# A change to a kernel

A Trainium2 kernel in Tile. Each change is traced through the code before it is run; then its result is given, and at the end why.

## The inputs

From the reference program:

~~~python
D_MODEL = 2048
BATCH = 1
SEQ = 128
DEPTH = 2
DEC_BATCH = 1
DEC_SEQ = 512
PAST_LEN = 256
GRID_W = 64
HEAD_DIM = 128
Q_BLOCK = 128
WINDOW = 128
ROPE_THETA = 10000.0
EPS = 1e-6
NEG_INF = -1e30
N_EVEN = (DEPTH + 1) // 2
N_ODD = DEPTH // 2
MIX_W = D_MODEL
HALF_W = MIX_W // 2
A_HEADS = HALF_W // HEAD_DIM
A_KV = A_HEADS // 4
A_GROUP = A_HEADS // A_KV
A_W = A_HEADS * HEAD_DIM
A_KV_W = A_KV * HEAD_DIM
B_W = HALF_W
C_HEADS = HALF_W // (2 * HEAD_DIM)
C_V_DIM = 2 * HEAD_DIM
C_QK_W = 2 * C_HEADS * HEAD_DIM
C_W = C_HEADS * C_V_DIM
D_HEADS = HALF_W // HEAD_DIM
D_KV = D_HEADS // 4
D_GROUP = D_HEADS // D_KV
D_W = D_HEADS * HEAD_DIM
D_KV_W = D_KV * HEAD_DIM
EVEN_SPLIT = (A_W, A_KV_W, A_KV_W, A_W, B_W, B_W, B_W, B_W)
ODD_SPLIT = (C_QK_W, C_QK_W, C_W, C_W, D_W, D_KV_W, D_KV_W, D_W)
EVEN_IN = sum(EVEN_SPLIT)
ODD_IN = sum(ODD_SPLIT)
kernel_name = 'hybrid_diffusion_prefix_trunk_step'
~~~

The reference program's inputs, by name, type and shape:

~~~text
x_prompt: float32 [1, 128, 2048]
x_sample: float32 [1, 512, 2048]
cache_a_k: float32 [1, 1, 2, 256, 128]
cache_a_v: float32 [1, 1, 2, 256, 128]
cache_c_k: float32 [1, 1, 2, 4, 256, 128]
cache_c_v: float32 [1, 1, 4, 256, 256]
cache_d_k: float32 [1, 1, 2, 256, 128]
cache_d_v: float32 [1, 1, 2, 256, 128]
c: float32 [1, 2048]
c_ctx: float32 [2048]
norm_g: float32 [2, 2048]
ada_w: float32 [2, 2048, 6144]
ada_b: float32 [2, 6144]
ev_w_in: float32 [1, 2048, 6656]
ev_w_out: float32 [1, 2048, 2048]
a_q_norm: float32 [1, 128]
a_k_norm: float32 [1, 128]
a_sink: float32 [1, 8]
b_conv: float32 [1, 3, 1024]
od_w_in: float32 [1, 2048, 6656]
od_w_out: float32 [1, 2048, 2048]
c_q_norm: float32 [1, 128]
c_k_norm: float32 [1, 128]
c_lambda: float32 [1, 4, 128]
c_out_norm: float32 [1, 256]
d_q_norm: float32 [1, 128]
d_k_norm: float32 [1, 128]
~~~

## The kernel

This version passes the check below. Parts that the changes do not touch are left out, as marked.

~~~python
import math
from contextlib import ExitStack
import ml_dtypes
import numpy as np
import concourse.bass as bass
import concourse.tile as tile
from concourse import mybir
from concourse._compat import with_exitstack
F32 = mybir.dt.float32
F32R = mybir.dt.float32r
BF16 = mybir.dt.bfloat16
AF = mybir.ActivationFunctionType
# ... lines 13 to 16 left out
P = 128
D = 2048
KT = D // P
NS = 512
NP = 128
NT = NS + NP
HALF = NT // 2
# ... lines 24 to 31 left out
OD = {n: o for n, o in zip(("cq", "ck", "cv", "cg", "dq", "dk", "dv", "dg"),
                           (0, 1024, 2048, 3072, 4096, 5120, 5376, 5632))}
P_BUFS = 4
W_BUFS = 4
TRANS = [0, 3, 4, 5]
GRACE = 3
RAW_AHEAD = 5
SPLIT_AHEAD = 3
# ... lines 40 to 46 stand in the diff
    V, A, PE, G = nc.vector, nc.scalar, nc.tensor, nc.gpsimd
    const = ctx.enter_context(tc.tile_pool(name="const", bufs=1))
    hpool = ctx.enter_context(tc.tile_pool(name="h", bufs=1))
    wpool = ctx.enter_context(tc.tile_pool(name="w", bufs=W_BUFS))
    small = ctx.enter_context(tc.tile_pool(name="small", bufs=4))
    dram = ctx.enter_context(tc.tile_pool(name="scratch", bufs=1, space=DRAM))
    pproj = ctx.enter_context(tc.tile_pool(name="pproj", bufs=1, space=PSUM))
    pS = ctx.enter_context(tc.tile_pool(name="pS", bufs=1, space=PSUM))
# ... lines 55 to 57 left out
    def load_rows(dst, name):
        nc.sync.dma_start(dst, I[name][0].partition_broadcast(P))
    pools = {}
    def open_pool(name):
        pools[name] = tc.tile_pool(name=name, bufs=1, reuse_waits="tile")
        pools["cur"] = pools[name].__enter__()
# ... lines 64 to 73 left out
    rows_a = wpool.tile([P, P], F32, tag="raw", name="rows_a")
    def x_load(b):
        src = I["x_sample"][0, b * P:(b + 1) * P, :] if b < 4 else I["x_prompt"][0]
        ts = []
        for g in range(2):
            ts.append(hpool.tile([P, 1024], F32, tag=f"h{15 - 2 * b - g}", name="xb"))
# ... lines 80 to 87 left out
    rows_b = wpool.tile([P, P], F32, tag="raw", name="rows_b")
# ... lines 89 to 96 left out
    th = wpool.tile([32, P], F32, tag="raw", name="th")
    A.activation(th, rows_a[0:32, :], AF.Tanh, scale=0.5)
    V.scalar_tensor_tensor(out=rows_a[0:32, :], in0=th, scalar=1.0, in1=rows_a[0:32, :],
                           op0=ALU.add, op1=ALU.mult)
# ... lines 101 to 129 left out
    def ada_on_pe(l, cb, h=0, n=4, spare=()):
        acc, m, wd = psT(), 2 if spare else 32 // n, n * P
        order, ws = list(range(KT)), []
# ... lines 133 to 159 left out
    def ada_on_dve(blocks, tags, parts=1, tie=lambda: None):
        wt, wd = tags[2:5], 512 // parts
        bufs = 3 if wt[0] == wt[1] else 1
        for l, cb in blocks:
# ... lines 164 to 196 left out
            ready.add((l, cb))
            yield
    ready = set()
    def need(l, n, fill):
        while (l, 8 + n // 4) not in ready:
            next(fill)
    def split(hi, lo, x):
        A.activation(hi, x, AF.Copy)
        V.tensor_sub(lo, x, hi)
    hs = {}
    def new_h(k):
# ... lines 208 to 216 stand in the diff
    def split_w(raw):
        wh = wpool.tile(raw.shape, F32R, tag="wh", name="wh")
        wl = wpool.tile(raw.shape, F32R, tag="wl", name="wl")
        split(wh, wl, raw)
        mark[0] = wl[:, 0, 0:1]
        return wh, wl
    HV = ((0, slice(0, HALF)), (1, slice(HALF, NT)))
    def proj_q(pp, part, qd, pos, halves=HV, alone=False, js=(0, 4)):
        wh, wl = part
        for half_i, sl in halves:
            ps = pp[half_i][:, 0:HALF]
            for j in range(*js):
                hi, lo = hs[qd * 4 + j]
                i = j - js[0]
                PE.matmul(ps, wh[:, i, :], hi[:, sl], start=(j == js[0] if alone else (pos == 0 and j == 0)), stop=False)
                PE.matmul(ps, wh[:, i, :], lo[:, sl], start=False, stop=False)
                PE.matmul(ps, wl[:, i, :], hi[:, sl], start=False, stop=(j == js[1] - 1 if alone else (pos == 3 and j == 3)))
    def new_pp(i):
        if i == 2:
            t = pS.tile([P, 1024], F32, tag="S", name="Sp")
            return t[:, 0:512], t[:, 512:1024]
        return tuple(pproj.tile([P, 512], F32, tag=f"p{h}{i}", name=f"p{h}") for h in "ab")
    prep, attn = [], []
    def advance(queue, n):
        for g in queue[:n]:
            if next(g, DONE) is DONE:
                queue.remove(g)
    def drain(queue):
        while queue:
            advance(queue, 1)
    credit, pace = [0.0], [0.0]
    def slot(fill=None, rate=0.0, steps=1.0):
        advance(prep, len(prep))
        pace[0] += steps
        while pace[0] >= 1.0:
            advance(attn, 1)
            pace[0] -= 1.0
        credit[0] += rate
        while credit[0] >= 1.0:
# ... lines 256 to 262 stand in the diff
            sums = {n: lead_pool.tile([P, NT], F32, name=f"sum{n}") for n in trans}
            held = [n for n in range(2 + len(trans)) if n not in trans]
            leads = [n for m in range(len(held) + 1) for n in trans[m:m + 1] + held[m:m + 1]]
            leads += trans[len(held) + 1:]
        else:
            leads, held, lp = list(range(min(3, len(jobs)) if make_h else 0)), [], None
        lead = len(leads)
        pps = {n: (sums[n][:, 0:HALF], sums[n][:, HALF:NT]) if n in trans
# ... lines 271 to 277 stand in the diff
            for hv in [HV[:1], HV[1:]] if by_half and pos == 0 else [HV]:
                for k in range(4 * qd + js[0], 4 * qd + js[1]):
                    make_h(k, hv) if by_half else make_h(k)
                for n in leads:
# ... lines 282 to 288 stand in the diff
                        for i, sl in HV:
                            if ui == 0:
                                A.copy(pps[n][i], pp[i][:, 0:HALF])
                            else:
                                V.tensor_add(pps[n][i], pps[n][i], pp[i][:, 0:HALF])
                        if summed:
# ... lines 295 to 301 stand in the diff
        raws, parts = {}, {}
        def run_ahead(t):
            for i in range(len(raws), min(t + RAW_AHEAD, len(quarters))):
                raws[i] = load_raw(w_ap, *quarters[i])
                j = len(parts)
                if j < t + SPLIT_AHEAD and j <= i:
                    parts[j] = split_w(raws[j])
            for j in range(len(parts), min(t + SPLIT_AHEAD, len(quarters))):
                parts[j] = split_w(raws[j])
        def begin(fn, pp):
            g = fn(pp)
            if g is not None:
                prep.append(g)
                advance(prep, 1)
        def settle():
            while pending:
                n = pending.pop(0)
                drain(prep)
# ... lines 320 to 322 left out
            drain(prep)
        pending = list(range(lead))
        if lead == len(jobs):
            def go_on():
# ... lines 327 to 339 left out
        for i in range(lead, len(jobs)):
# ... lines 341 to 362 left out
            drain(prep)
# ... lines 364 to 369 left out
    def run_pairs(cols, w_ap, mov, room, begin, part, done, tail):
# ... lines 371 to 411 left out
        ops, parts = {}, {}
        q1, z, u2, u4 = room
# ... lines 414 to 452 left out
        for i, (p, name) in enumerate(seq):
            ps, rows_ = pproj.tile([P, 512], F32, tag=f"p{'ab'[i % 2]}{i // 2 % 2}", name="pq")[:, 0:HALF], mov[MOV[name]]
            for h in range(2):
                wh, wl = parts[2 * i + h]
                for j in range(4):
                    hi, lo = rows_(4 * h + j)
# ... lines 459 to 477 left out
        s = ap.tile([P, NT], F32, tag="stg", name="stg", bufs=2)
        for i, sl in HV:
            A.copy(s[:, sl], pp[i][:, 0:HALF])
        return s
    def to_rows(src, sample):
        t = psT()
        for i, b in enumerate(range(4) if sample else (4,)):
# ... lines 485 to 488 left out
    def gate(ap, pp, dst):
        t = ap.tile([P, NT], F32, tag="stg", name="gt_t", bufs=2)
        for i, sl in HV:
            A.activation(t[:, sl], pp[i][:, 0:HALF], AF.Tanh, scale=0.5)
            V.scalar_tensor_tensor(out=dst[:, sl], in0=t[:, sl], scalar=1.0, in1=pp[i][:, 0:HALF],
                                   op0=ALU.add, op1=ALU.mult)
    def k_gen(ap, pp, tag, src, gain, new_out):
        raw = ap.tile([P, 2, P], F32, tag="ctxk", name="ctxk", bufs=1)
        nc.sync.dma_start(raw, src.rearrange("(c p) d -> p c d", p=P))
        x = stage(ap, pp)
# ... lines 499 to 505 stand in the diff
                A.activation(junk, t[:, i * P:(i + 1) * P], AF.Square, accum_out=ss[:, b:b + 1])
            if sample:
                V.tensor_mul(kg[:, 0:4, :], t.rearrange("p (b f) -> p b f", b=4),
# ... lines 509 to 511 left out
        r = small.tile([P, 5], F32, tag="r", name="r")
        V.tensor_scalar(ss, ss, 1.0 / P, EPS, ALU.mult, ALU.add)
# ... lines 514 to 516 left out
        m1 = ap.tile([P, 4, P], F32, tag="rp", name="m1", bufs=3)
        m2 = ap.tile([P, 4, P], F32, tag="rp", name="m2", bufs=3)
# ... lines 519 to 522 left out
        V.scalar_tensor_tensor(out=z[:, :, 0, :], in0=x[:, :, 1, :], scalar=-1.0, in1=sinR,
                               op0=ALU.mult, op1=ALU.mult)
# ... lines 525 to 528 left out
        drain(attn)
        hi, lo = (ap.tile([P, 896], F32R, tag=tag + t, name=tag + t) for t in "hl")
        st[tag] = (hi, lo)
# ... lines 532 to 539 left out
    def q_gen(ap, pp, tag, gain, then=None, wait=True):
        x = ap.tile([P, NT], F32, tag="stg", name="qx", bufs=2)
        sq = ap.tile([P, NT], F32, tag="stg", name="qsq", bufs=2)
        for i, sl in HV:
            A.activation(x[:, sl], pp[i][:, 0:HALF], AF.Copy, scale=gain)
            A.activation(sq[:, sl], pp[i][:, 0:HALF], AF.Square)
        sw = ap.tile([P, NS], F32, tag="rp", name="qsw", bufs=3)
        for d in range(4):
            A.copy(sw[32 * d:32 * d + 32, :], x[32 * (d ^ 1):32 * (d ^ 1) + 32, 0:NS])
        V.tensor_mul(sw, sw, sinT)
        m = ap.tile([P, NS], F32, tag="rp", name="qm", bufs=3)
# ... lines 551 to 554 left out
        for g, o in enumerate((0, 256, 384)):
            PE.matmul(ss[32 * g:32 * g + 32, 0:256], ones, sq[:, o:o + 256], start=True, stop=True,
                      tile_position=(0, 32 * g))
        sb = ap.tile([96, 256], F32, tag="qs", name="qs", bufs=1)
        A.copy(sb, ss[0:96, 0:256])
        if wait:
            yield
        t = psT()
        for j in range(2):
            PE.transpose(t[:, j * 96:(j + 1) * 96], sb[:, j * P:(j + 1) * P], ident[0:96, 0:96])
# ... lines 565 to 575 stand in the diff
        if then:
            attn.append(then())
    def ctx_v(ap, src, hi, lo, w):
        raw = ap.tile([P, 2, w], F32, tag="ctxv", name="ctxv", bufs=1)
        nc.sync.dma_start(raw, src.rearrange("(c p) d -> p c d", p=P))
        split(hi[:, 0:2, :], lo[:, 0:2, :], raw)
    def v_gen(ap, pp, src, new_out, w=P, j=0, then=None):
        x = stage(ap, pp)
        yield
        if j == 0:
            drain(attn)
            st["v"] = tuple(ap.tile([P, 7, w], F32R, tag=t, name=t) for t in ("vh", "vl"))
            ctx_v(ap, src, *st["v"], w)
        hi, lo = st["v"]
        cols = slice(j * P, (j + 1) * P)
        t = to_rows(cols_of(x), True)
        split(hi[:, 2:6, cols], lo[:, 2:6, cols], t.rearrange("p (b f) -> p b f", b=4))
# ... lines 593 to 599 left out
    def soft(ap, width, s, n, rsc, nsink=None, sink=None):
        nm = small.tile([P, 1], F32, tag="nm", name="nm")
        V.tensor_reduce(nm, s, axis=AX.X, op=ALU.max, negate=True)
# ... lines 603 to 606 left out
        p = ap.tile([P, width], F32, tag="P", name="p", bufs=P_BUFS)
# ... lines 608 to 616 left out
    def pt_group(ap, pieces):
# ... lines 618 to 621 left out
        hi = ap.tile([P, 512], F32R, tag="pth", name="pth", bufs=2)
        lo = ap.tile([P, 512], F32R, tag="ptl", name="ptl", bufs=2)
        split(hi[:, 0:n], lo[:, 0:n], t[:, 0:n])
        return hi, lo
    def scores(q, blk, k, segs, masks=()):
        s = pS.tile([P, 1024], F32, tag="S", name="S")
        bs = slice(blk * P, (blk + 1) * P)
        for dst, k0, n in segs:
            ms = [(m, o) for m, o in masks if dst <= o < dst + n]
            d, ks = s[:, dst:dst + n], slice(k0, k0 + n)
            PE.matmul(d, q[0][:, bs], k[0][:, ks], start=True, stop=False)
            PE.matmul(d, q[0][:, bs], k[1][:, ks], start=False, stop=False)
            PE.matmul(d, q[1][:, bs], k[0][:, ks], start=False, stop=not ms)
            for i, (m, o) in enumerate(ms):
                PE.matmul(s[:, o:o + P], identb, m, start=False, stop=(i == len(ms) - 1))
        return s
    PROMPT_SEGS = [(0, CTX + NS - P, 2 * P)]
    DENSE_SEGS = [(128, 0, 384), (512, 384, 384)]
    def blk_plan(blk, banded):
        if blk == 4:
            return PROMPT_SEGS, (), P, 2 * P, [6]
        if not banded:
            return DENSE_SEGS, (), 128, 896, [0, 1, 2, 3, 4, 5]
        lo_b, hi_b = max(0, blk - 1), min(3, blk + 1)
        nb = (hi_b - lo_b + 1) * P
        masks = []
        if blk > 0:
            masks.append((mask_lo, 512))
        if blk < 3:
# ... lines 651 to 659 stand in the diff
            last = len(plan(u)[4])
            for c0 in cs:
                if c0 < last:
                    pts[u, c0] = pt_group(ap, [p[:, c * P:(c + 1) * P] for c in range(c0, min(c0 + 2, last))
                                               for p in ps[u]])
        def weigh(u, cs):
            chunks = plan(u)[4]
            if u not in os:
                os[u] = psT()[:, 0:256]
            for c0 in cs:
                for i in range(c0, min(c0 + 2, len(chunks))):
                    c, js, pt = chunks[i], slice((i - c0) * 256, (i - c0) * 256 + 256), pts[u, c0]
                    PE.matmul(os[u], v[0][:, c, :], pt[0][:, js], start=(i == 0), stop=False)
                    PE.matmul(os[u], v[0][:, c, :], pt[1][:, js], start=False, stop=False)
                    PE.matmul(os[u], v[1][:, c, :], pt[0][:, js], start=False, stop=(i == len(chunks) - 1))
            if max(cs) + 2 >= len(chunks):
# ... lines 676 to 682 stand in the diff
            ps.setdefault(u, []).append(p)
        for u in range(6):
            if u >= 2 and len(plan(u - 2)[4]) > 4:
                weigh(u - 2, [4])
            if u < 5:
                score(u, 0)
            if u >= 1:
                groups(u - 1, [0, 2])
            yield
            if u < 5:
                score(u, 1)
            if u >= 1:
                weigh(u - 1, [0, 2])
                groups(u - 1, [4])
            if u < 5:
                yield
        done()
    CS = ((0, slice(0, HALF), slice(0, HALF), 0),
          (1, slice(HALF, NS), slice(0, NS - HALF), 0),
          (1, slice(NS, NT), slice(NS - HALF, HALF), 1))
# ... lines 703 to 709 left out
    gains = {n: vec[:, 154 + i:155 + i] for i, n in enumerate(("a_q_norm", "c_q_norm", "d_q_norm"))}
    gains.update({n: gain_rows[:, i, :] for i, n in enumerate(("a_k_norm", "c_k_norm", "d_k_norm"))})
# ... lines 712 to 715 left out
    fill0 = ada_on_dve(ada_rest[:N_FILL0], ("acc0", "acc1", "adaw", "adaw", "adaw", "z"))
    fill1 = ada_on_dve(ada_rest[N_FILL0:], ("acc0", "acc1", "adaw", "adaw", "adaw", "adaw"), 2,
                       lambda: mark[-1])
    ydram = [dram.tile([P, NT], F32, name=f"yd{k}") for k in range(KT)]
# ... lines 720 to 726 stand in the diff
    def y_maker(tags, width, held=()):
        def make(k):
            if k in held:
                drain(attn)
                t = y[k]
            else:
                t = pools["cur"].tile([P, width], F32, tag=tags[k % len(tags)], name="yin", bufs=4 // len(tags))[:, 0:NT]
                nc.sync.dma_start(t, ydram[k])
            hi, lo = new_h(k)
            split(hi, lo, t)
# ... lines 737 to 741 left out
    def x_block(b, ts):
        s4 = small.tile([P, 2], F32, tag="s4", name="s4")
        for g in range(4):
# ... lines 745 to 750 left out
            if g % 2 == 0:
                junk = pS.tile([P, 1024], F32, tag="S", name="sqj")
                A.activation(junk, ts[g // 2], AF.Square, accum_out=s4[:, g // 2:g // 2 + 1])
        ss = small.tile([P, 1], F32, tag="nm", name="ssx")
        V.tensor_reduce(ss, s4, axis=AX.X, op=ALU.add)
# ... lines 756 to 776 left out
    def h0_maker(k):
        x = xT[k // 4][:, k % 4, :]
        t = h_t[k % 2]
        for sl, c in TOKS:
            V.scalar_tensor_tensor(out=t[:, sl], in0=x[:, sl], scalar=gsc[0][:, k, c:c + 1], in1=rows[:, sl],
                                   op0=ALU.mult, op1=ALU.mult)
        hi, lo = new_h(k)
        for sl, c in TOKS:
            A.activation(hi[:, sl], t[:, sl], AF.Identity, bias=mod[0][:, k, c:c + 1])
            V.scalar_tensor_tensor(out=lo[:, sl], in0=t[:, sl], scalar=mod[0][:, k, c:c + 1], in1=hi[:, sl],
                                   op0=ALU.add, op1=ALU.subtract)
        if k == KT - 1:
            nc.sync.dma_start(tables, I["k_tables"])
            V.tensor_scalar(nsink, sink, -1.0, None, ALU.mult)
    def keep(ui, n, pp):
        g = {(4, 0): 0, (4, 4): 1, (5, 0): 2, (5, 4): 3}.get((ui, n))
        if g is not None:
# ... lines 794 to 798 left out
    def k_job(tag, src, gain, new_out):
        return lambda pp: k_gen(pools["cur"], pp, tag, src, gains[gain], new_out)
    def v_job(src, new_out, *a):
        return lambda pp: v_gen(pools["cur"], pp, src, new_out, *a)
# ... lines 803 to 809 stand in the diff
    def gate_job(i):
        def f(pp):
            if i - i % 2 not in gated:
                gated[i - i % 2] = y_pair(i - i % 2)
            gate(pools["cur"], pp, y[i])
# ... lines 815 to 825 stand in the diff
                    A.copy(d, o)
            def done():
# ... lines 828 to 834 stand in the diff
            ap = pools["cur"]
            if i < 8 and not load:
                drain(attn)
            if load and i % 2 == 0:
                y_pair(i)
                for k in (i, i + 1):
                    nc.sync.dma_start(y[k], ydram[k])
            t = ap.tile([P, NT], F32, tag="stg", name="gt_t", bufs=2)
            g = ap.tile([P, NT], F32, tag="rp", name="gg", bufs=3)
            for j, sl in HV:
                A.activation(t[:, sl], pp[j][:, 0:HALF], AF.Tanh, scale=0.5)
                V.scalar_tensor_tensor(out=g[:, sl], in0=t[:, sl], scalar=1.0, in1=pp[j][:, 0:HALF],
                                       op0=ALU.add, op1=ALU.mult)
            V.tensor_mul(y[i], y[i], g)
            save_y(i)
        return f
# ... lines 851 to 853 left out
        def f(pp):
            ap = pools["cur"]
            z = ap.tile([P, 644], F32, tag="z", name="z", bufs=1)
            for c in (0, 513, 514, 643):
                V.memset(z[:, c:c + 1], 0.0)
            u = st["u"]
            V.tensor_mul(z[:, 1:1 + HALF], pp[0][:, 0:HALF], u[:, 0:HALF])
            V.tensor_mul(z[:, 1 + HALF:1 + NS], pp[1][:, 0:NS - HALF], u[:, HALF:NS])
            V.tensor_mul(z[:, 515:643], pp[1][:, NS - HALF:HALF], u[:, SPLIT])
            t = ap.tile([P, 642], F32, tag="rp", name="cv", bufs=3)
            V.tensor_scalar(t, z[:, 0:642], conv_w[:, 0, i:i + 1], None, ALU.mult)
            for j in (1, 2):
                V.scalar_tensor_tensor(out=t, in0=z[:, j:j + 642], scalar=conv_w[:, j, i:i + 1], in1=t,
                                       op0=ALU.mult, op1=ALU.add)
            st["cv"] = t
        return f
    def b_job(i):
        def f(pp):
            if i % 2 == 0:
                y_pair(8 + i)
            t, d = st["cv"], y[8 + i]
            V.tensor_mul(d[:, 0:HALF], pp[0][:, 0:HALF], t[:, 0:HALF])
            V.tensor_mul(d[:, HALF:NS], pp[1][:, 0:NS - HALF], t[:, HALF:NS])
            V.tensor_mul(d[:, SPLIT], pp[1][:, NS - HALF:HALF], t[:, 514:642])
        return f
    jobs = []
# ... lines 880 to 882 left out
    for i in range(4):
        kv, h = i // 2, 2 * i
# ... lines 885 to 896 left out
    run_tiles(jobs, I["ev_w_in"][0], h0_maker, fill0, FILL0, ada_group, trans=TRANS, grace=GRACE, cut=((0, 2), (2, 4)),
              summed=keep, led=even_start, lead_in=lambda: ada_on_pe(0, 0, 0, 2))
    drain(prep)
    for _ in fill0:
# ... lines 901 to 903 left out
    W_OUT = [I["ev_w_out"][0], I["od_w_out"][0]]
    T, t1 = [], []
    def big(tag, shape=(P, NT), dtype=F32, bufs=1):
        n = 6 * HALF if tag[0] == "T" else 8 * P
        return pools["cur"].tile([P, n], dtype, tag=tag, name=tag, bufs=bufs)
    def forms(src):
# ... lines 910 to 918 left out
        for j in range(8):
# ... lines 920 to 933 left out
            t1.append(d)
            yield
    def res_load(l, n):
        st["xr", n] = pools["cur"].tile([P, NT], F32, tag="xr", name="xr", bufs=3)
        nc.sync.dma_start(st["xr", n], xdram[n] if l else x0dram[n // 4][:, n % 4 * NT:(n % 4 + 1) * NT])
    def res_sum(l, n, src, cs):
        xr = st["xr", n]
        for i, dsl, ssl, c in cs:
            V.scalar_tensor_tensor(out=xr[:, dsl], in0=src[:, ssl], scalar=hgt[l][:, n, c:c + 1],
                                   in1=xr[:, dsl], op0=ALU.mult, op1=ALU.add)
    def late_yin(k):
        t = pools["cur"].tile([P, NT], F32, tag="xr", name="yin", bufs=3)
        nc.sync.dma_start(t, ydram[k])
        split(*new_h(k), t)
    def half_of(k0, i):
        sl = HV[i][1]
        return lambda j: (hs[k0 + j][0][:, sl], hs[k0 + j][1][:, sl])
# ... lines 951 to 957 stand in the diff
            while len(raws) < min(t + 4, len(quarters)):
                raws.append(load_raw(w, *quarters[len(raws)]))
            while len(parts) < min(t + SPLIT_AHEAD, len(quarters)):
                parts.append(split_w(raws[len(parts)]))
        run_ahead(0)
        go_on()
        for n in range(3, n0):
            pp, t = new_pp((n - 3) % 2), 4 * (n - 3)
            for hv in ([HV] if n < n0 - 1 else [HV[1:], HV[:1]]):
                for qd in range(4):
                    proj_q(pp, parts[t + qd], qd, qd, hv)
                    run_ahead(min(t + qd + 1, len(quarters) - 3))
                    advance(attn, 1 if len(hv) == 2 else 2)
                    go_on()
                if len(hv) == 1 and hv[0][0]:
                    drain(attn)
                    for j in range(8):
                        hi, lo = hs[j]
                        split(hi[:, HALF:NT], lo[:, HALF:NT], t1[j])
            while n == n0 - 1 and go_on():
                pass
            drain(prep)
            g = job(n)(pp)
            if g is not None:
                prep.append(g)
                advance(prep, 1)
        run_pairs([(cols[n], cols[n + 1]) for n in range(n0, len(cols), 2)], w,
# ... lines 985 to 991 stand in the diff
                res_load(l, n)
                for i in range(2):
                    res_sum(l, n, pp[i], CS[:1] if i == 0 else CS[1:])
                yield
                finish(n)
            return f
        def later(n):
            yield
            finish(n)
        def begin(p):
            for t in range(2):
                res_load(l, n0 + 2 * p + t)
        def part(p, t, h, src):
            res_sum(l, n0 + 2 * p + t, src, CS[1:] if h else CS[:1])
        seen = set()
        def done(p, t, h, src):
            n = n0 + 2 * p + t
            part(p, t, h, src)
            if n >= KT - 2:
                last(t, h)
# ... lines 1012 to 1018 stand in the diff
            return make_y0(k)
        if k == 8:
            close("even")
            open_pool("mid")
            st["acc"] = pools["cur"].tile([P, NT], F32, name="acc")
            st["sq"] = pools["cur"].tile([P, NT], F32, name="sq")
            attn.append(forms(ydram))
        late_yin(k)
    def squares(n, sl=slice(0, NT)):
        if n == 0:
            A.activation(st["acc"], st["xr", n], AF.Square)
        else:
            A.activation(st["sq"][:, sl], st["xr", n][:, sl], AF.Square)
# ... lines 1032 to 1035 left out
    def x1_last(t, h):
        n, sl = KT - 2 + t, HV[h][1]
# ... lines 1038 to 1042 left out
        if h:
            drain(prep)
    def norm_half(n, h):
        sl = HV[h][1]
# ... lines 1047 to 1076 left out
    def h1_maker(k, hv):
# ... lines 1078 to 1090 left out
        hi, lo = hs[k]
        toks = TOKS if len(hv) == 2 else (((0, slice(0, HALF), 0, 0),), CS[1:])[hv[0][0]]
        toks = [(x[-3], x[-1]) if len(x) == 4 else x for x in toks]
        for sl, c in toks:
# ... lines 1095 to 1097 left out
        sl = slice(toks[0][0].start, toks[-1][0].stop)
# ... lines 1099 to 1101 left out
    def odd_start():
        ap = pools["cur"]
        lam4 = ap.tile([P, 4, P], F32, tag="rp", name="lam4", bufs=3)
        nc.sync.dma_start(lam4, I["c_lambda"][0].rearrange("a d -> (a d)").partition_broadcast(P)
                          .rearrange("p (a d) -> p a d", a=4))
        lp = ap.tile([P, 2, P], F32, tag="rp", name="lp", bufs=3)
        V.tensor_mul(lp, lam4[:, 0:4:2, :], lam4[:, 1:4:2, :])
        ls = small.tile([P, 2], F32, tag="ls", name="ls", bufs=1)
        V.tensor_reduce(ls, lp, axis=AX.X, op=ALU.add)
        le = small.tile([P, 2], F32, tag="le", name="le", bufs=1)
        A.activation(le, ls, AF.Exp)
        V.tensor_sub(nlam, le[:, 1:2], le[:, 0:1])
        V.tensor_scalar(nlam, nlam, -LAM_INIT, None, ALU.add)
        con = ap.tile([P, 2 * P], F32, name="con")
        st["con"] = con
        nc.sync.dma_start(con, I["c_out_norm"][0].partition_broadcast(P))
# ... lines 1118 to 1135 stand in the diff
            pp, rr, ll = zip(*maps)
            maps.clear()
            w = small.tile([P, 1], F32, tag="w", name="w")
            V.scalar_tensor_tensor(out=w, in0=ll[0], scalar=nlam, in1=rr[1], op0=ALU.mult, op1=ALU.mult)
            V.scalar_tensor_tensor(out=pp[0][:, 0:n], in0=pp[1][:, 0:n], scalar=w, in1=pp[0][:, 0:n],
                                   op0=ALU.mult, op1=ALU.add)
# ... lines 1142 to 1146 left out
        def weigh(u):
            chunks = blk_plan(u, False)[4]
            last = len(chunks) - 1
            o = psT()[:, 0:256]
            for i, c in enumerate(chunks):
                ph, pl = (x[:, (i % 4) * P:(i % 4) * P + P] for x in pts[u][i // 4])
                PE.matmul(o, ph, v[0][:, c, :], start=(i == 0), stop=False)
                PE.matmul(o, ph, v[1][:, c, :], start=False, stop=False)
                PE.matmul(o, pl, v[0][:, c, :], start=False, stop=(i == last))
# ... lines 1156 to 1162 stand in the diff
            G.tensor_tensor(rn, ssq, half[:, 0:1], op=ALU.pow)
            V.scalar_tensor_tensor(out=on, in0=on, scalar=rn, in1=st["con"], op0=ALU.mult, op1=ALU.mult)
            ons[u] = on
        def out(u):
            x = psT()
# ... lines 1168 to 1177 stand in the diff
            if u < 5:
                score(u, 0)
            if 1 <= u < 6:
                groups(u - 1)
            if u < 6:
                yield
            if u < 5:
                score(u, 1)
            if 1 <= u < 6:
                weigh(u - 1)
# ... lines 1188 to 1195 stand in the diff
        return lambda t, sl, src: (
            A.activation(st[t][:, sl], src, AF.Tanh, scale=0.5),
            V.scalar_tensor_tensor(out=g[:, sl], in0=st[t][:, sl], scalar=1.0, in1=src, op0=ALU.add, op1=ALU.mult),
            nc.gpsimd.dma_start(gdram[FRONT[n]], g) if (n in half_done) else half_done.add(n))
    half_done, outs = set(), {}
    def front_job(n):
        def f(pp):
            put = gate_out(n)
            for i, sl in HV:
                put(("sq", "acc")[i], sl, pp[i][:, 0:HALF])
# ... lines 1206 to 1209 left out
    def front_done(p, t, h, src):
        outs[t](("sq", "acc")[t], HV[h][1], src)
    def front_tail(name):
        if name == "P6":
            for g in range(3):
                t, ks = big("w8", bufs=4), range(3 * g, min(3 * g + 3, 8))
                for i, k in enumerate(ks):
                    nc.sync.dma_start(t[:, i * HALF:(i + 1) * HALF], hdram[k][:, HALF:NT])
                for i, k in enumerate(ks):
                    hi, lo = hs[k]
                    split(hi[:, HALF:NT], lo[:, HALF:NT], t[:, i * HALF:(i + 1) * HALF])
    project(I["od_w_in"][0], [(OD["cg"] + i * P) if i < 8 else OD["dg"] + (i - 8) * P for i in FRONT], N_FRONT, h1_maker,
            front_job, front_begin, None, front_done, front_tail, by_half=True)
    nc.sync.dma_start(tables, I["k_tables"])
    close("mid")
# ... lines 1225 to 1261 stand in the diff
        if k == 4:
            for _ in fill1:
                pass
            drain(attn)
# ... lines 1266 to 1272 stand in the diff
            nc.sync.dma_start(t, ydram[k])
            split(*new_h(k), t)
    def rows_out(n):
        xr = st["xr", n]
        ot = pools["cur"].tile([P, 5, P], F32, tag="ot", name="ot", bufs=2)
        A.copy(ot[:, 0:4, :], to_rows(cols_of(xr), True).rearrange("p (b f) -> p b f", b=4))
        A.copy(ot[:, 4, :], to_rows(cols_of(xr), False))
        nc.gpsimd.dma_start(O["y_sample"][0, :, n * P:(n + 1) * P].rearrange("(b p) d -> p b d", p=P), ot[:, 0:4, :])
        nc.gpsimd.dma_start(O["y_prompt"][0, :, n * P:(n + 1) * P], ot[:, 4, :])
    def rows_later(n):
        yield
        rows_out(n)
    def rows_last(t, h):
        n = KT - 2 + t
        if t:
            if h == 0:
                prep.append(rows_later(n))
            return
        if h == 0:
            st["ot"] = pools["cur"].tile([P, 5, P], F32, tag="ot", name="ot", bufs=2)
        xr, ot, tr, bs = st["xr", n], st["ot"], psT(), (2, 3, 4) if h else (0, 1)
        for i, b in enumerate(bs):
            PE.transpose(tr[:, i * P:(i + 1) * P], xr[:, b * P:(b + 1) * P], ident)
        A.copy(ot[:, bs[0]:bs[0] + 2, :], tr[:, 0:2 * P].rearrange("p (b f) -> p b f", b=2))
        nc.sync.dma_start(O["y_sample"][0, bs[0] * P:(bs[0] + 2) * P, n * P:(n + 1) * P]
                          .rearrange("(b p) d -> p b d", p=P), ot[:, bs[0]:bs[0] + 2, :])
# ... lines 1299 to 1305 stand in the diff
        "b_conv", "od_w_in", "od_w_out", "c_q_norm", "c_k_norm", "c_lambda", "c_out_norm", "d_q_norm", "d_k_norm"]
_OUTS = {"y_prompt": (1, 128, 2048), "y_sample": (1, 512, 2048),
         "new_a_k": (1, 1, 2, 128, 128), "new_a_v": (1, 1, 2, 128, 128),
         "new_c_k": (1, 1, 2, 4, 128, 128), "new_c_v": (1, 1, 4, 128, 256),
         "new_d_k": (1, 1, 2, 128, 128), "new_d_v": (1, 1, 2, 128, 128)}
def _shape_constants():
# ... lines 1312 to 1316 left out
    def cols(a, sign):
# ... lines 1318 to 1320 left out
    tables = np.concatenate([rows(np.cos(ang)), rows(np.sin(ang)), cols(np.cos(ang), 1), cols(np.sin(ang), -1)], axis=1)
    band = np.stack([np.where(j < i, -1e30, 0.0), np.where(j > i, -1e30, 0.0), np.eye(P)], axis=1)
    return {"k_ident": np.eye(P, dtype=np.float32), "k_tables": np.ascontiguousarray(tables),
            "k_band": np.ascontiguousarray(band.astype(ml_dtypes.bfloat16))}
# ... lines 1325 to 1331 stand in the diff
    for name, a in data.items():
        arrays[f"in_{name}"] = a
        I[name] = nc.dram_tensor(f"in_{name}", a.shape, mybir.dt.from_np(a.dtype), kind="ExternalInput").ap()
    for name, shape in _OUTS.items():
        O[name] = nc.dram_tensor(f"out_{name}", shape, F32, kind="ExternalOutput").ap()
    with tile.TileContext(nc) as tc:
        trunk_kernel(tc, I, O)
    r = _run(nc, [arrays], core_ids=[0])
    return tuple(r.results[0][f"out_{name}"] for name in _OUTS)
~~~

## The check

Each version is built for the chip and then run in the instruction-level simulator with its race detector on. The run must end, and the outputs must be finite and agree with the reference within bounds. A version can fail by a data race, a semaphore race, a deadlock, NaN or inf, wrong values, a read of memory that it has not written, or a refusal by the build. The simulator fills memory that was never written with NaN and refuses most reads of bytes that still belong to an earlier tile. Tile gives a tile its slot at its first write; tiles of one tag take their slots in the order in which the code first writes them, while other ready work may be reordered; a deadlock over slots is found when the kernel is built.

## Change 1, to the kernel above

~~~diff
--- before.py
+++ after.py
@@ -40,7 +40,7 @@
 N_FILL0 = 12
 FILL0 = 1.2
 FILL1 = 1.0
-FILL1_FROM = 4
+FILL1_FROM = 16
 @with_exitstack
 def trunk_kernel(ctx: ExitStack, tc: tile.TileContext, I: dict, O: dict):
     nc = tc.nc
@@ -208,9 +208,9 @@
         t = hpool.tile([P, 2, NT], F32R, tag=f"h{k}", name=f"h{k}")
         hs[k] = t[:, 0, :], t[:, 1, :]
         return hs[k]
-    def load_raw(w_ap, col, qd, js=(0, 4)):
+    def load_raw(w_ap, col, qd, js=(0, 4), queue=None):
         raw = wpool.tile([P, js[1] - js[0], P], F32, tag="raw", name="raw")
-        nc.sync.dma_start(raw, w_ap[(qd * 4 + js[0]) * P:(qd * 4 + js[1]) * P, col:col + P]
+        (queue or nc.sync).dma_start(raw, w_ap[(qd * 4 + js[0]) * P:(qd * 4 + js[1]) * P, col:col + P]
                           .rearrange("(k p) n -> p k n", p=P))
         return raw
     mark = [None]
@@ -256,7 +256,7 @@
             next(fill, None)
             credit[0] -= 1.0
     def run_tiles(jobs, w_ap, make_h, fill=None, rate=0.0, ahead=None, order=(0, 1, 2, 3), before=None,
-                  last=None, by_half=False, trans=[], grace=0, cut=None, summed=None, led=None, fill_from=0, lead_in=None, steps=lambda i: 1.0):
+                  last=None, by_half=False, trans=[], grace=0, cut=None, summed=None, led=None, fill_from=0, lead_in=None, steps=lambda i: 1.0, lead_steps=(1, 1, 1, 1)):
         if trans:
             lp = tc.tile_pool(name="lead", bufs=1, side="right")
             lead_pool = lp.__enter__()
@@ -271,7 +271,8 @@
                else new_pp(1 + held.index(n) if trans else n) for n in leads}
         units = [(pos, qd, js) for pos, qd in enumerate(order) for js in (cut if cut and pos in (0, 3) else [(0, 4)])]
         for ui, (pos, qd, js) in enumerate(units if leads else ()):
-            raws = {n: load_raw(w_ap, jobs[n][0], qd, js) for n in leads[:W_BUFS]}
+            queue = nc.gpsimd if trans and ui else None
+            raws = {n: load_raw(w_ap, jobs[n][0], qd, js, queue) for n in leads[:W_BUFS]}
             if ui == 0 and lead_in:
                 lead_in()
             parts = {n: split_w(raws[n]) for n in raws}
@@ -282,7 +283,7 @@
                     if ahead and n == leads[1] and ui + 1 < len(units):
                         ahead(*units[ui + 1][1:])
                     if n not in parts:
-                        parts[n] = split_w(load_raw(w_ap, jobs[n][0], qd, js))
+                        parts[n] = split_w(load_raw(w_ap, jobs[n][0], qd, js, nc.gpsimd if trans else None))
                     if n in trans:
                         pp = new_pp(0)
                         proj_q(pp, parts[n], qd, pos, alone=True, js=js)
@@ -295,7 +296,8 @@
                             summed(ui, n, pps[n])
                     else:
                         proj_q(pps[n], parts[n], qd, pos, hv, js=js)
-                    advance(attn, 1)
+                    for _ in range(lead_steps[pos]):
+                        advance(attn, 1)
         if led:
             led()
         quarters = [(col, qd) for col, _ in jobs[lead:] for qd in range(4)]
@@ -499,7 +501,7 @@
         yield
         ss = small.tile([P, 5], F32, tag="ss", name="ss")
         kg = ap.tile([P, 5, P], F32, tag="rp", name="kg", bufs=3)
-        junk = ap.tile([P, P], F32, tag="junk", name="junk", bufs=1)
+        junk = ap.tile([P, P * st["sets"]], F32, tag="junk", name="junk", bufs=1)[:, 0:P]
         for sample in (True, False):
             t = to_rows(cols_of(x), sample)
             for i, b in enumerate(range(4) if sample else (4,)):
@@ -565,11 +567,12 @@
         u = small.tile([P, 6], F32, tag="ss", name="u")
         V.tensor_scalar(u.rearrange("p (j g) -> p j g", j=2),
                         t[:, 0:192].rearrange("p (j g x) -> p j g x", j=2, g=3)[:, :, :, 0], P * EPS, None, ALU.add)
-        drain(attn)
-        r6 = small.tile([P, 6], F32, tag="r" + tag, name="r" + tag, bufs=1)
+        while len(attn) >= st["sets"]:
+            advance(attn, 1)
+        r6 = small.tile([P, 6], F32, tag="r" + tag, name="r" + tag, bufs=2)
         G.tensor_tensor(r6, u, half[:, 0:6], op=ALU.pow)
         r = [r6[:, c:c + 1] for c in (0, 3, 1, 4, 5)]
-        hi, lo = (ap.tile([P, NT], F32R, tag=tag + t, name=tag + t) for t in "hl")
+        hi, lo = (ap.tile([P, NT], F32R, tag=tag + t, name=tag + t, bufs=st["sets"]) for t in "hl")
         split(hi[:, 0:NS], lo[:, 0:NS], m)
         split(hi[:, SPLIT], lo[:, SPLIT], x[:, SPLIT])
         st[tag] = (hi, lo, r)
@@ -651,9 +654,9 @@
             masks.append((mask_hi, 512 + (blk + 1 - lo_b) * P))
         return ([(256, 0, CTX), (512, CTX + lo_b * P, nb)], masks, 256, 512 + nb,
                 [0, 1] + [2 + b for b in range(lo_b, hi_b + 1)])
-    def pair_gen(ap, width, k, banded, emit, done, sinks):
-        v = st["v"]
+    def pair_gen(ap, width, k, v, qs, banded, begin, emit, done, sinks):
         ps, pts, os = {}, {}, {}
+        begin()
         def plan(u):
             return blk_plan(u, banded)
         def groups(u, cs):
@@ -676,7 +679,7 @@
                 emit(u, os.pop(u))
         def score(u, j):
             segs, masks, lo, hi, _ = plan(u)
-            q = st[f"q{j}"]
+            q = qs[j]
             s = scores(q, u, k, segs, masks)
             p, rl, _ = soft(ap, width, s[:, lo:hi], hi - lo, q[2][u], *sinks[j])
             V.tensor_scalar(p[:, 0:hi - lo], p[:, 0:hi - lo], rl, None, ALU.mult)
@@ -720,7 +723,7 @@
     x0dram = [dram.tile([P, 4 * NT + 1], F32, name=f"x0d{g}") for g in range(4)]
     xdram, hdram, gdram = ([dram.tile([P, NT], F32, name=f"{n}{k}") for k in range(KT)] for n in ("xd", "hd", "gd"))
     y = [None] * KT
-    st = {}
+    st = {"sets": 1}
     def save_y(*ks):
         for k in ks:
             nc.gpsimd.dma_start(ydram[k], y[k])
@@ -803,7 +806,7 @@
     def q_job(tag, gain, then=None):
         return lambda pp: q_gen(pools["cur"], pp, tag, gains[gain], then)
     def y_pair(i):
-        t = pools["cur"].tile([P, 2, NT], F32, tag="y", name="y", bufs=2)
+        t = pools["cur"].tile([P, 2, NT], F32, tag="y", name="y", bufs=3 - st["sets"])
         y[i], y[i + 1] = t[:, 0, :], t[:, 1, :]
         return t
     gated = {}
@@ -815,11 +818,13 @@
         return f
     def pair_then(width, kk, i, banded, gated):
         def then():
-            if not banded:
-                gated[i] = gates_back(i)
-            t = gated[i] if i in gated else y_pair(i)
+            t = []
+            def begin():
+                if not banded:
+                    gated[i] = gates_back(i)
+                t.append(gated[i] if i in gated else y_pair(i))
             def emit(blk, o):
-                d, o = t[:, :, blk * P:(blk + 1) * P], o.rearrange("p (j q) -> p j q", j=2)
+                d, o = t[0][:, :, blk * P:(blk + 1) * P], o.rearrange("p (j q) -> p j q", j=2)
                 if i in gated:
                     V.tensor_mul(d, o, d)
                 else:
@@ -828,7 +833,7 @@
                 if i in gated:
                     save_y(i, i + 1)
             sinks = [(nsink[:, j:j + 1], sink[:, j:j + 1]) if banded else () for j in (i, i + 1)]
-            return pair_gen(pools["cur"], width, st[kk], banded, emit, done, sinks)
+            return pair_gen(pools["cur"], width, st[kk], st["v"], (st["q0"], st["q1"]), banded, begin, emit, done, sinks)
         return then
     def late_gate_job(i, load=False):
         def f(pp):
@@ -951,7 +956,7 @@
     def form_of(i):
         return lambda j: (T[j][:, 0, i * HALF:(i + 1) * HALF], T[j][:, 1, i * HALF:(i + 1) * HALF])
     def project(w, cols, n0, maker, job, begin, part, done, tail, **kw):
-        go_on = run_tiles([(cols[n], job(n)) for n in range(3)], w, maker, order=(0, 2, 1, 3), **kw)
+        go_on = run_tiles([(cols[n], job(n)) for n in range(3)], w, maker, **{"order": (0, 2, 1, 3), **kw})
         quarters = [(cols[n], qd) for n in range(3, n0) for qd in range(4)]
         raws, parts = [], []
         def run_ahead(t):
@@ -985,7 +990,7 @@
                   {"B11": half_of(0, 0), "T1": half_of(0, 1), "B21": half_of(8, 0), "B22": half_of(8, 1),
                    "T2": form_of(0), "T3": form_of(1), "T4": form_of(2)}, room, begin, part, done, tail)
         drain(prep)
-    def project_out(l, maker, finish, last, tail):
+    def project_out(l, maker, finish, last, tail, **kw):
         n0 = N_SINGLE[l]
         def job(n):
             def f(pp):
@@ -1012,7 +1017,7 @@
             elif n in seen:
                 prep.append(later(n))
             seen.add(n)
-        project(W_OUT[l], [n * P for n in range(KT)], n0, maker, job, begin, part, done, tail)
+        project(W_OUT[l], [n * P for n in range(KT)], n0, maker, job, begin, part, done, tail, **kw)
     make_y0 = y_maker(("q0h", "q0l", "q1h", "q1l"), NT)
     def y0_maker(k):
         if k < 4:
@@ -1118,18 +1123,17 @@
         V.tensor_scalar(con, con, 1.0 - LAM_INIT, None, ALU.mult)
     def diff_then(h):
         def then():
-            return diff_gen(pools["cur"], h, gates_back(2 * h))
+            return diff_gen(pools["cur"], h, st["v"], [(st[f"k{m}"], st[f"q{m}"]) for m in range(2)])
         return then
-    def diff_gen(ap, h, gt):
-        v = st["v"]
-        t = y_pair(2 * h) if gt is None else gt
+    def diff_gen(ap, h, v, kq):
+        t = gates_back(2 * h)
         ps, pts, ons, rls = {}, {}, {}, {}
         maps = []
         def score(u, m):
             segs, masks, lo, hi, _ = blk_plan(u, False)
             n = hi - lo
-            q = st[f"q{m}"]
-            s = scores(q, u, st[f"k{m}"], segs)
+            k, q = kq[m]
+            s = scores(q, u, k, segs)
             maps.append(soft(ap, 768, s[:, lo:hi], n, q[2][u]))
             if m == 0:
                 return
@@ -1156,7 +1160,7 @@
             on = ap.tile([P, 256], F32, tag="on", name="on", bufs=2)
             V.tensor_scalar(on, o, rls[u], None, ALU.mult)
             ssq = small.tile([P, 1], F32, tag="ssq", name="ssq")
-            junk = ap.tile([P, 256], F32, tag="junk2", name="junk2")
+            junk = ap.tile([P, 256], F32, tag="junk", name="junk")
             A.activation(junk, on, AF.Square, accum_out=ssq)
             V.tensor_scalar(ssq, ssq, 1.0 / 256, EPS, ALU.mult, ALU.add)
             rn = small.tile([P, 1], F32, tag="rn", name="rn")
@@ -1168,10 +1172,7 @@
             for j in range(2):
                 PE.transpose(x[:, j * P:(j + 1) * P], ons[u][:, j * P:(j + 1) * P], ident)
             d, x = t[:, :, u * P:(u + 1) * P], x[:, 0:256].rearrange("p (j q) -> p j q", j=2)
-            if gt is None:
-                A.copy(d, x)
-            else:
-                V.tensor_mul(d, x, d)
+            V.tensor_mul(d, x, d)
         for u in range(7):
             if u >= 2:
                 out(u - 2)
@@ -1188,8 +1189,7 @@
             if u < 6:
                 yield
         save_y(2 * h, 2 * h + 1)
-    heads = (3, 0, 1, 2)
-    FRONT = [i for i in range(KT) if i // 2 != heads[0]]
+    FRONT = list(range(KT))
     N_FRONT = 6
     def gate_out(n):
         g = pools["cur"].tile([P, NT], F32, tag="xr", name="g", bufs=3)
@@ -1225,37 +1225,32 @@
     open_pool("odd")
     odd_start()
     def gates_back(i):
-        if i not in FRONT:
-            return None
         t = y_pair(i)
         for j in range(2):
             nc.sync.dma_start(t[:, j, :], gdram[i + j])
         return t
     gated.clear()
+    st["sets"] = 2
     jobs = []
-    for n, h in enumerate(heads):
+    for n in range(4):
+        kv, h = n // 2, 2 * n
+        then = pair_then(768, f"k{kv}", 8 + h, False, gated)
+        jobs.append((OD["dq"] + h * P, q_job("q0", "d_q_norm")))
+        jobs.append((OD["dq"] + (h + 1) * P, q_job("q1", "d_q_norm", then if n % 2 else None)))
+        if n % 2 == 0:
+            jobs.append((OD["dk"] + kv * P, k_job(f"k{kv}", I["cache_d_k"][0, 0, kv], "d_k_norm", O["new_d_k"][0, 0, kv])))
+            jobs.append((OD["dv"] + kv * P, v_job(I["cache_d_v"][0, 0, kv], O["new_d_v"][0, 0, kv], P, 0, then)))
+    for h in range(4):
+        for m in range(2):
+            jobs.append((OD["cq"] + (m * 4 + h) * P, q_job(f"q{m}", "c_q_norm")))
         for m in range(2):
             jobs.append((OD["ck"] + (m * 4 + h) * P,
                          k_job(f"k{m}", I["cache_c_k"][0, 0, m, h], "c_k_norm", O["new_c_k"][0, 0, m, h])))
-            jobs.append((OD["cq"] + (m * 4 + h) * P, q_job(f"q{m}", "c_q_norm")))
         for j in range(2):
             jobs.append((OD["cv"] + h * 256 + j * P,
                          v_job(I["cache_c_v"][0, 0, h], O["new_c_v"][0, 0, h][:, j * P:(j + 1) * P], 256, j,
                                diff_then(h) if j else None)))
-    brisk = set()
-    for n in range(4):
-        kv, h = n // 2, 2 * n
-        if n % 2 == 0:
-            jobs.append((OD["dk"] + kv * P, k_job(f"k{kv}", I["cache_d_k"][0, 0, kv], "d_k_norm", O["new_d_k"][0, 0, kv])))
-            jobs.append((OD["dv"] + kv * P, v_job(I["cache_d_v"][0, 0, kv], O["new_d_v"][0, 0, kv])))
-        jobs.append((OD["dq"] + h * P, q_job("q0", "d_q_norm")))
-        jobs.append((OD["dq"] + (h + 1) * P, q_job("q1", "d_q_norm", pair_then(768, f"k{kv}", 8 + h, False, gated))))
-        if n % 2 == 0:
-            brisk |= {len(jobs), len(jobs) + 1}
-    for j in range(2):
-        jobs.append((OD["cg"] + heads[0] * 256 + j * P, late_gate_job(2 * heads[0] + j, True)))
-    run_tiles(jobs, I["od_w_in"][0], None, fill1, FILL1, fill_from=FILL1_FROM,
-              steps=lambda i: 1.5 if i in brisk else 1.0)
+    run_tiles(jobs, I["od_w_in"][0], None, fill1, FILL1, fill_from=FILL1_FROM)
     drain(prep)
     advance(attn, 1)
     def y1_maker(k):
@@ -1266,7 +1261,7 @@
             close("odd")
             open_pool("fin")
             attn.append(forms(ydram))
-        if k % 8 >= 4:
+        if 4 <= k < 8:
             late_yin(k)
         else:
             t = pools["cur"].tile([P, 768], F32, tag="P", name="yin", bufs=P_BUFS)[:, 0:NT]
@@ -1299,7 +1294,7 @@
         if h:
             V.tensor_copy(ot[:, 4, :], tr[:, 2 * P:3 * P])
             nc.scalar.dma_start(O["y_prompt"][0, :, n * P:(n + 1) * P], ot[:, 4, :])
-    project_out(1, y1_maker, rows_out, rows_last, lambda name: None)
+    project_out(1, y1_maker, rows_out, rows_last, lambda name: None, order=(0, 2, 3, 1), lead_steps=(2, 1, 1, 1))
     close("fin")
 _INS = ["x_prompt", "x_sample", "cache_a_k", "cache_a_v", "cache_c_k", "cache_c_v", "cache_d_k", "cache_d_v",
         "c", "c_ctx", "norm_g", "ada_w", "ada_b", "ev_w_in", "ev_w_out", "a_q_norm", "a_k_norm", "a_sink",
@@ -1325,7 +1320,7 @@
 def kernel(**inputs):
     import concourse.bacc as _bacc
     from concourse.bass_utils import run_bass_kernel_spmd as _run
-    nc = _bacc.Bacc("TRN2", target_bir_lowering=False, num_devices=1, dynamic_dma_scratch_size=8192)
+    nc = _bacc.Bacc("TRN2", target_bir_lowering=False, num_devices=1, dynamic_dma_scratch_size=4096)
     arrays, I, O = {}, {}, {}
     data = {n: np.ascontiguousarray(inputs[n]) for n in _INS}
     data.update(_shape_constants())
~~~

### Trace

1. Hunks in order.
- `FILL1_FROM` 4 to 16: the odd phase's fill starts later.
- `load_raw` gains `queue`; some tag `raw` loads move to `nc.gpsimd`.
- `run_tiles` gains `lead_steps`; the lead loop advances `attn` that often.
- `junk` in `k_gen` becomes `P * st["sets"]` wide and `junk2` joins its tag.
- `q_gen`: a partial drain; `r6` gets 2 slots; `q0h`, `q0l`, `q1h`, `q1l` get `st["sets"]` slots.
- `pair_gen`, `pair_then`, `diff_gen`: k, v and q captured at append; `y_pair` moved to the generator's first step; `y` has `3 - sets` slots.
- `project`, `project_out`: `order` can be overridden.
- `FRONT` covers all 16 gates; the late gate jobs are gone; D heads run before C heads; `y1_maker` uses tag `P` for k 12..15.
- Order (0, 2, 3, 1) and `lead_steps` (2, 1, 1, 1) for the last projection.
- DMA scratch 8192 to 4096.

2. `load_raw`. With `TRANS` = [0, 3, 4, 5], `held` is [1, 2] and `leads` is [0, 1, 3, 2, 4, 5]. For unit 0, four raws load on sync, and 4 and 5 load on gpsimd. From unit 1 all go on gpsimd. Source and target are both F32, with no transpose and no PSUM, so the operands are legal for the Pool queue. Does a changed queue lose order? Each load writes a fresh `raw` tile that `split_w` reads, and Tile tracks that edge by semaphore. For its slot each load waits only on accesses earlier in the code, so no backward cycle appears there.

3. Scratch. A full raw load has 4 * 128 = 512 runs of 512 B. By the Trainium skill's DMA page the rings lie in an SBUF carveout over 16 partitions each way; 4096 B / 16 B = 256 descriptors per partition, so 4096 across 16. Spread over 16 engines, 512 runs make 32 each plus one. `rows_out` already sends 4 * 128 runs on this queue. The builder's own lower bound for the scratch is not printed, and the skill does not state one.

4. `q_gen`, the sets. Even phase: `sets` is 1, so `while len(attn) >= 1` is the old drain. Odd phase, D: q of n=0 takes slot a, then k0 and v0, and `attn` = [D0]. For n=1, length 1 is below 2, so q takes slot b; append gives [D0, D1]. For n=2 `while len(attn) >= 2` finishes D0, and q takes slot a while D1 keeps b. `k_gen` then runs `drain(attn)` before it writes `k1`. D2 uses a, D3 b; C0's q finishes D2 and takes a, and its k drains D3. C1 takes b while C0 runs, and so on to C3. No third set is live. `r6` follows with 2 slots.

5. Could an older generator read newer q? `pair_gen` now receives `(st["q0"], st["q1"])` in `then()`, and `diff_gen` receives the list of `(k, q)`. D1's q overwrites `st["q0"]` while D0 runs, but D0 holds its own tuples. For D0 `then` hangs on the v job, the fourth job, by which time q0, q1 and k0 are set. For n=1 it hangs on q1, where `st[tag] = (hi, lo, r)` precedes `attn.append(then())`, and v0 is still current. For C, `then` hangs on j=1. The middle of the job loop is left out, but its `drain(prep)` is printed and each `begin` adds one generator.

6. v and k lifetimes. `v_gen` with j == 0 drains `attn` before new `vh` and `vl`. C's w=256 tile shares a tag with D's w=128, and a slot has the largest size. Every k write has `drain(attn)` above it. D1 reads k0 and v0 while only q jobs pass, which do not touch them.

7. `y` with one slot. Is a second pair taken while the first lives? `begin()` and `t = gates_back(2 * h)` run at the generator's first step, and `advance(attn, 1)` touches only `queue[:1]`. D1 starts after D0 returned, so D0's `save_y` is already in the code; the gate load into `y` waits for that DMA to release the slot. The load sits on sync, while the save is on gpsimd and depends on earlier attention only. No cycle.

8. Even phase after the deferral. Does a late `begin` pick another tile? `late_gate_job` drains `attn` for i < 8 before it reads `y[i]`, and `y_maker` drains for held k, so `y[i]` exists. The even pool's `y` still has 3 - 1 = 2 slots, and a slot is taken at first write, which already came in `emit` for an ungated pair. The even job list is partly left out; nothing printed needs an earlier `y_pair`.

9. Gates. `gates_back(i)` reads `gdram[i]` and `gdram[i+1]` for all i. `FRONT = list(range(KT))` makes `project` write all: 6 single columns and (16 - 6) / 2 = 5 pairs. The column expression covers `cg` for i < 8 and `dg` from 8. Each `g` is stored once both halves are in, through `half_done`. Part of `front_begin` is left out; the other lines index by `FRONT[n]`. Thus `V.tensor_mul(d, x, d)` always finds a loaded gate. In `pair_then`, `gated[i]` is set in `begin`, so `emit` multiplies and `done` saves. `gated.clear()` comes first.

10. Order of the last projection. D heads write y 8..15, C heads 0..7. When `y1_maker` starts only C3, y 6 and 7, can be pending, as k jobs drained C0 to C2. Order (0, 2, 3, 1) makes k 0..3, 8..11, 12..15, 4..7. The first twelve need D and C0, C1, all saved. k = 4 does `drain(attn)` before its load, covering 6 and 7. Does k 12..15 use tag `P` after the odd pool closed? `close("odd")` is at k == 4, now later, so `P` belongs to the odd pool, while 4..7 use `late_yin` in `fin`. The four `P` slots serve two or three live score tiles plus one `yin`, which its `split` frees at once.

11. Accumulation. `proj_q` starts at pos == 0 and stops at pos == 3, j == 3, both by position, so the new quarter order keeps one start and one stop. `lead_steps[pos]` has four entries. `forms` now begins at the last position and gets fewer steps; `drain(attn)` in the last single column closes it before `t1[j]` is read and before `run_pairs`.

12. `fill1`. Jobs number 12 + 24 = 36, each of four quarters, and the fill counts quarters, so starting after quarter 16 is in range. `for _ in fill1` at k == 4 finishes it before the odd pool closes and before `res_sum` reads `hgt[1]`. The tie `mark[-1]` names the newest `wl`, still held.

13. `junk`: both writers only write it as an activation's output and none reads it; 256 columns fit the [P, 256] tile. The unwritten half is not read.

14. Space in the odd pool. q tags: 4 * 2560 = +10240 B. `y`: 2 * 640 * 4 = 5120 B fewer. `junk2` merged: before 512 + 1024, after 1024, so -512. Scratch: -4096. Net +512 B, and `r6` adds two small slots, at least 48 B. The total cannot be formed, since pools are partly unprinted. In the even, mid and fin phases the scratch change outweighs the `r6` growth. The growth is small against what the halved scratch was meant to balance, but it stays a risk.

15. Weighing. No fault was found in slots, ordering, captured names or gates. The riskiest new access is the second q set written while the previous pair reads its own; it is closed by `while len(attn) >= st["sets"]` with the captured tuples. The early `ydram` reads for k 12..15 close by the D-first job order. What remains is the build's space or scratch limit, then some hidden line in `run_pairs` with five pairs. The forecast is a pass.

Verdict before the run: it passes the check (chance of passing: 78 in 100).

### Result

The version deadlocked.

~~~text
DeadlockException: Deadlock detected!
Tile S_24311 (needed by I-24312, InstMatmult from kernel.py::635) is waiting for a slot of tag 'S' (without tag= or offset=, a tile's tag is its name) of pool 'pS' (bufs=1); all of that tag's slots are held by Sp_24070.
Tile wh_24633 (needed by I-24635, InstActivation from kernel.py::204) is waiting for a slot of tag 'wh' (without tag= or offset=, a tile's tag is its name) of pool 'w' (bufs=4); all of that tag's slots are held by wh_24398, wh_24402, wh_24406, wh_24629.
Tile raw_24766 (needed by I-24767, InstDMACopy from kernel.py::213) is waiting for a slot of tag 'raw' (without tag= or offset=, a tile's tag is its name) of pool 'w' (bufs=4); all of that tag's slots are held by raw_24625, raw_24627, raw_24762, raw_24764.
If the tiles on a line above must be live at the same time, raise bufs= for their tag or give some of them another tag.
  line 1332, in kernel: with tile.TileContext(nc) as tc:
~~~

## Trying a fix

Score tile `S_24311` (I-24312, a matmul) waits for `pS`'s only slot, held by `Sp_24070`, the third lead column's accumulator from `new_pp(2)`. C3 is appended by the last v job. Without the two late gate jobs it gets one step from `advance(attn, 1)` and four at lead columns 0 and 1 before `Sp` is written; `diff_gen` needs ten for its scores. `Sp` closes at position 3, whose k = 4..7 include y 6 and 7, saved only by C3: a cycle. The `wh_24633` and `raw_24766` waits are likely its backlog. Removing those gate jobs after the last attention set it off. All ten scores must precede `Sp`'s first write. Six steps before the projection plus the four existing ones supply that, keeping the job order, quarter order and `lead_steps`. The even projection's pacing is unchanged.

~~~diff
--- before.py
+++ after.py
@@ -1253,5 +1253,6 @@
     run_tiles(jobs, I["od_w_in"][0], None, fill1, FILL1, fill_from=FILL1_FROM)
     drain(prep)
-    advance(attn, 1)
+    for _ in range(6):
+        advance(attn, 1)
     def y1_maker(k):
         if k == 4:
~~~

Steps 1 to 6 precede the projection, 7 and 8 follow lead column 0, and 9 and 10 follow column 1, so `score(4, 1)` comes before `Sp`. The last three steps need no `S` tile and end at position 1. Tag `P` has two score tiles live beside the first `yin` loads, within four slots. The count has no margin, and hidden space or scratch limits or a second fault in the later projection remain possible; a pass is likelier. Chance of passing: 77 in 100.

The patched version passed the check.

The run confirms that nothing blocks the build once six steps of `diff_gen` come before the projection, and that outputs pass with every hunk of change 1 kept. It does not test each hunk alone, and the patched version was not run on a chip. This cures the fault. Five more steps lose their overlap with the leads. That the count is exact rests on left-out lines 364 to 369 not advancing `attn` once C3 is appended, which the try did not say; any step there would only add margin.

## Why change 1 failed

A slot is taken at a tile's first write, and tiles of one tag take theirs in code order, as the check states. So long-lived tiles must not take all of a tag's slots before a later short-lived tile of that tag when their own completion needs what that short-lived tile feeds; here the tag has one slot.

Before the change, two `late_gate_job` entries followed the last attention. Their slots gave `attn` time to issue its scores, though how many steps they gave lies partly in lines left out.

On a chip. The build stops while the instructions are being ordered, so no program exists and nothing reaches a chip.

The trace in hindsight. No step visited the PSUM tag `S`. Step 10 stated the decisive fact, "only C3, y 6 and 7, can be pending", but followed it only through `ydram` and tag `P`. Step 11 checked the start and stop flags of the new quarter order and the length of `lead_steps`, not what each advance would allocate. Step 15's "No fault was found in slots" therefore assumed that `S` was free.

`t = pS.tile([P, 1024], F32, tag="S", name="Sp")` in `new_pp`, the same tag in `scores`, and `bufs=1` on `pS` show the clash. Counting `diff_gen`'s scores against the advances that come before lead column 2 finds it. The patched version makes the two counts equal, with no step to spare.

To carry over. When a change moves which work is still pending at a phase boundary, find each tag whose slots the next phase's long-lived tiles can all take, count the pending work's requests for it that come later in the code, and check whether the completion of those long-lived tiles needs the pending work's output.
